# A change to a kernel

A Trainium2 kernel in Tile. Each change is traced through the code before it is run; then its result is given, and at the end why.

## The inputs

From the reference program:

~~~python
D_MODEL = 1024
BATCH = 1
SEQ = 2048
DEPTH = 1
ATTN_HEADS = 8
HEAD_DIM = 64
ATTN_WIDTH = ATTN_HEADS * HEAD_DIM
GMLP_GROUPS = 4
GMLP_GROUP_DIM = 128
GMLP_WIDTH = GMLP_GROUPS * GMLP_GROUP_DIM
MIX_WIDTH = ATTN_WIDTH + GMLP_WIDTH
IN_WIDTH = 3 * ATTN_WIDTH + 2 * GMLP_WIDTH
CHUNK = 128
WINDOW_DILATIONS = ((128, 1), (512, 4), (2048, 16))
BLOCK = 128
D_FF = 4 * D_MODEL
EPS = 1e-6
kernel_name = "hybrid_dilated_attn_gmlp_block"
_first_inputs = setup_inputs
_narrow_inputs = setup_inputs
_drawn_inputs = setup_inputs
def setup_inputs(seed: int = 0) -> dict:
    key = jax.random.key(seed)
    ks = jax.random.split(key, 16)
    f32 = jnp.float32
    def nrm(k, shape, scale):
        return jax.random.normal(k, shape, f32) * scale
    L = DEPTH
    return {
        "x": jax.random.normal(ks[0], (BATCH, SEQ, D_MODEL), f32),
        "norm1_g": 1.0 + nrm(ks[1], (L, D_MODEL), 0.02),
        "w_in": nrm(ks[2], (L, D_MODEL, IN_WIDTH), D_MODEL ** -0.5),
        "q_norm_g": 1.0 + nrm(ks[3], (L, HEAD_DIM), 0.02),
        "k_norm_g": 1.0 + nrm(ks[4], (L, HEAD_DIM), 0.02),
        "ln_v_g": 1.0 + nrm(ks[5], (L, GMLP_GROUPS, GMLP_GROUP_DIM), 0.02),
        "ln_v_b": nrm(ks[6], (L, GMLP_GROUPS, GMLP_GROUP_DIM), 0.02),
        "w_spatial": nrm(ks[7], (L, GMLP_GROUPS, CHUNK, CHUNK), CHUNK ** -0.5),
        "b_spatial": 1.0 + nrm(ks[8], (L, GMLP_GROUPS, CHUNK), 0.1),
        "attn_out_g": 1.0 + nrm(ks[9], (L, ATTN_WIDTH), 0.02),
        "gmlp_out_g": 1.0 + nrm(ks[10], (L, GMLP_WIDTH), 0.02),
        "w_out": nrm(ks[11], (L, MIX_WIDTH, D_MODEL), MIX_WIDTH ** -0.5),
        "norm2_g": 1.0 + nrm(ks[12], (L, D_MODEL), 0.02),
        "w_ff1": nrm(ks[13], (L, D_MODEL, D_FF), D_MODEL ** -0.5),
        "w_ff2": nrm(ks[14], (L, D_FF, D_MODEL), D_FF ** -0.5),
    }
def setup_inputs(seed=0):
    import zlib
    import numpy as np
    out = dict(_first_inputs(seed))
    spreads = {}
    factors = {'q_norm_g': 4.551,
     'k_norm_g': 5.818,
     'ln_v_g': 8.0,
     'ln_v_b': 8.0,
     'attn_out_g': 5.419,
     'gmlp_out_g': 5.092,
     'norm2_g': 3.817}
    for name, (base, spread) in spreads.items():
        noise = np.random.default_rng([zlib.crc32(name.encode()), seed]).standard_normal(out[name].shape)
        drawn = base * np.exp(spread * noise) if base else spread * noise
        out[name] = __import__('jax').numpy.asarray(drawn.astype(out[name].dtype))
    for name, factor in factors.items():
        out[name] = (out[name] * factor).astype(out[name].dtype)
    return out
def setup_inputs(seed=0):
    out = dict(_narrow_inputs(seed))
    wider = {'ln_v_g': 4.29, 'ln_v_b': 4.1, 'b_spatial': 3.53, 'attn_out_g': 3.97, 'gmlp_out_g': 3.99}
    for name, times in wider.items():
        mean = out[name].mean()
        out[name] = (mean + times * (out[name] - mean)).astype(out[name].dtype)
    return out
def setup_inputs(seed=0):
    import zlib
    import numpy as np
    out = dict(_drawn_inputs(seed))
    spreads = {}
    factors = {}
    for name, (base, spread) in spreads.items():
        noise = np.random.default_rng([zlib.crc32(name.encode()), seed]).standard_normal(out[name].shape)
        drawn = base * np.exp(spread * noise) if base else spread * noise
        out[name] = __import__('jax').numpy.asarray(drawn.astype(out[name].dtype))
    for name, factor in factors.items():
        out[name] = (out[name] * factor).astype(out[name].dtype)
    return out
~~~

## The kernel

This version passes the check below. Parts that the changes do not touch are left out, as marked.

~~~python
from contextlib import ExitStack
import concourse.bass as bass
import concourse.tile as tile
from concourse import mybir
from concourse.masks import make_identity
from concourse._compat import with_exitstack
F32 = mybir.dt.float32
F32R = mybir.dt.float32r
AF = mybir.ActivationFunctionType
ALU = mybir.AluOpType
AX = mybir.AxisListType
PSUM = bass.MemoryType.PSUM
DRAM = bass.MemoryType.DRAM
P = 128
S = 2048
D = 1024
H = 8
HD = 64
AW = H * HD
GW = 512
NG = 4
DFF = 4096
EPS = 1e-6
NT = S // P
KD = D // P
VW = 2 * HD + 2
NEG = -30000.0
@with_exitstack
# ... lines 29 to 48 left out
):
# ... lines 50 to 55 left out
    out = out[0]
    f32 = lambda t: t.bitcast(F32)
    const = ctx.enter_context(tc.tile_pool(name="const", bufs=1))
    dram = ctx.enter_context(tc.tile_pool(name="dram", bufs=1, space=DRAM))
    qt_d = dram.tile([H, P, S], F32, name="qt_d")
    kt_d = dram.tile([H, P, S], F32, name="kt_d")
    v_d = dram.tile([H, S, VW], F32, name="v_d")
    mx_d = dram.tile([H, S], F32, name="mx_d")
    rd_d = dram.tile([H, S], F32, name="rd_d")
    ge_d = dram.tile([2, P, GW], F32, name="ge_d")
    at_d = dram.tile([AW, S], F32, name="at_d")
    x1_d = [dram.tile([512, D], F32, name=f"x1_d{b}") for b in range(S // 512)]
    ident = const.tile([P, P], F32, name="ident")
    make_identity(nc, ident)
    expo = const.tile([P, 8], F32, name="expo")
    nc.vector.memset(expo, -0.5)
    ones_c = const.tile([P, 1], F32, name="ones_c")
    nc.vector.memset(ones_c, 1.0)
    g1 = const.tile([P, KD], F32, name="g1")
    nc.scalar.dma_start(g1, norm1_g[0].rearrange("(k p) -> p k", p=P))
    def split_sb(dst_hi, dst_lo, raw, scale=None):
        if scale is None:
            nc.scalar.activation(dst_hi, raw, AF.Copy)
            nc.vector.tensor_tensor(dst_lo, raw, f32(dst_hi), ALU.subtract)
        else:
            nc.scalar.activation(dst_hi, raw, AF.Copy, scale=scale)
            nc.vector.scalar_tensor_tensor(dst_lo, raw, scale, f32(dst_hi), ALU.mult, ALU.subtract)
    def split_ps(dst_hi, dst_lo, ps):
        nc.scalar.activation(dst_hi, ps, AF.Copy)
        nc.vector.tensor_tensor(dst_lo, ps, f32(dst_hi), ALU.subtract)
    def inv_rms(dst, ssq, n):
        nc.vector.tensor_scalar(dst, ssq, 1.0 / n, EPS, ALU.mult, ALU.add)
        nc.gpsimd.tensor_tensor(dst, dst, expo[: dst.shape[0], : dst.shape[1]], ALU.pow)
    def inv_rms_n(pool, dst, ssq, n, name):
        w = dst.shape[1]
        t = pool.tile([P, 2, w], F32, tag=name, name=name, bufs=4)
        v, a = t[:, 0, :], t[:, 1, :]
        nc.vector.tensor_scalar(v, ssq, 1.0 / n, EPS, ALU.mult, ALU.add)
        nc.scalar.activation(dst, v, AF.Sqrt)
        nc.vector.reciprocal(dst, dst)
        nc.vector.tensor_tensor(a, dst, dst, ALU.mult)
        nc.vector.scalar_tensor_tensor(a, v, -0.5, a, ALU.mult, ALU.mult)
        nc.vector.scalar_tensor_tensor(dst, a, 1.5, dst, ALU.add, ALU.mult)
    def gemm3(ps, pairs):
        n = len(pairs)
        for i, (ah, al, bh, bl) in enumerate(pairs):
            nc.tensor.matmul(ps, ah, bh, start=(i == 0), stop=False)
            nc.tensor.matmul(ps, ah, bl, start=False, stop=False)
            nc.tensor.matmul(ps, al, bh, start=False, stop=(i == n - 1))
    def load_x_t(pool, pst, t, nx=3, nxt=2, newton=False):
        xt = pool.tile([P, D], F32, tag="xt", name="xt", bufs=nx)
        nc.sync.dma_start(xt, x[t * P : (t + 1) * P, :])
        ss = pool.tile([P, 2], F32, tag="xss", name="xss", bufs=4)
        xn = pool.tile([P, D], F32, tag="xn", name="xn", bufs=1)
        nc.scalar.activation(xn, xt, AF.Square, accum_out=ss[:, 0:1])
# ... lines 111 to 115 left out
        xh = pool.tile([P, KD, P], F32R, tag="xh", name="xh", bufs=nxt)
        xl = pool.tile([P, KD, P], F32R, tag="xl", name="xl", bufs=nxt)
        transpose_split(pst, xn, xh, xl)
        return xt, xh, xl
    def transpose_split(pst, src, dh, dl):
        n = src.shape[1] // P
        for k0 in range(0, n, 4):
            ps = pst.tile([P, 4, P], F32, tag="tr", name="ps_tr")
            for k in range(k0, k0 + 4):
                nc.tensor.transpose(ps[:, k - k0, :], src[:, k * P : (k + 1) * P], ident)
            split_ps(dh[:, k0 : k0 + 4, :], dl[:, k0 : k0 + 4, :], ps)
    wgp = tc.tile_pool(name="wgp", bufs=1, reuse_waits="tile")
    wgp_pool = wgp.__enter__()
    def wg_tiles():
        hi = [wgp_pool.tile([P, 512], F32R, tag=f"zh{k}", name=f"zh{k}") for k in range(KD)]
        lo = [wgp_pool.tile([P, 512], F32R, tag=f"zl{k}", name=f"zl{k}") for k in range(KD)]
        return hi, lo
    wg = {}
    def sweep1():
        with ExitStack() as st:
            wp = st.enter_context(tc.tile_pool(name="w1p", bufs=1, reuse_waits="tile"))
            xp = st.enter_context(tc.tile_pool(name="x1p", bufs=2, reuse_waits="tile"))
            pst = st.enter_context(tc.tile_pool(name="ps_t1", bufs=2, space=PSUM, reuse_waits="tile"))
            psm = st.enter_context(tc.tile_pool(name="ps_m1", bufs=4, space=PSUM, reuse_waits="tile"))
            pss = st.enter_context(tc.tile_pool(name="ps_s1", bufs=2, space=PSUM, reuse_waits="tile"))
            mask_po = wp.tile([P, 2, P], F32, name="mask_po")
            mask_op = wp.tile([P, 2, P], F32, name="mask_op")
# ... lines 143 to 147 left out
            gq = wp.tile([P, 2], F32, name="gq")
# ... lines 149 to 152 left out
            gqk = wp.tile([P, 1], F32, name="gqk")
            nc.vector.scalar_tensor_tensor(gqk, gq[:, 0:1], HD ** -0.5, gq[:, 1:2], ALU.mult, ALU.mult)
            zh, zl = wg_tiles()
            wh = [zh] + [[wp.tile([P, AW], F32R, name=f"wh{c}_{k}") for k in range(KD)] for c in (1, 2)]
            wl = [zl] + [[wp.tile([P, AW], F32R, name=f"wl{c}_{k}") for k in range(KD)] for c in (1, 2)]
            vts = []
            for i in range(2):
                vt = wp.tile([P, H, VW], F32R, name=f"vt{i}")
                nc.gpsimd.memset(f32(vt[:, :, HD : HD + 2]), 1.0)
                vts.append(vt)
            mrow = wp.tile([H, S], F32, name="mrow")
            xs = [None] * NT
            xs[0] = load_x_t(xp, pst, 0, nx=2, newton=True)
            with tc.tile_pool(name="stg", bufs=6, reuse_waits="tile") as stg:
                for c in range(3):
                    for k0 in range(0, KD, 2):
                        raw = stg.tile([P, 2, AW], F32, tag="wraw", name="wraw")
# ... lines 170 to 174 left out
            sp = st.enter_context(tc.tile_pool(name="s1", bufs=2, reuse_waits="tile"))
            kring = sp.tile([P, NG, 1024], F32R, name="kring", bufs=1)
            def normed(ps):
                sq = sp.tile([P, AW], F32, tag="sq", name="sq", bufs=1)
                nc.scalar.activation(sq, ps, AF.Square)
                ss = sp.tile([P, 2, H], F32, tag="qss", name="qss", bufs=4)
                nc.vector.tensor_reduce(ss[:, 0, :], sq.rearrange("p (h d) -> p h d", d=HD), axis=AX.X, op=ALU.add)
                inv_rms_n(sp, ss[:, 1, :], ss[:, 0, :], HD, "qnw")
                qn = sp.tile([P, AW], F32, tag="qn", name="qn", bufs=2)
# ... lines 184 to 188 left out
                )
                return qn
            def transposed(qn, gain, hi, lo):
                pt = pst.tile([P, 4, P], F32, tag="tr", name="ps_tr")
                for j in range(4):
                    nc.tensor.transpose(pt[:, j, :], qn[:, j * P : (j + 1) * P], ident)
                if gain is None:
                    split_ps(hi, lo, pt)
                else:
                    nc.scalar.activation(hi, pt, AF.Copy, scale=gain)
                    nc.vector.scalar_tensor_tensor(lo, pt, gain, f32(hi), ALU.mult, ALU.subtract)
            def store_t(dst, part, src, toks):
                for hh in range(2):
                    nc.sync.dma_start(
                        dst[hh::2, part * HD : (part + 1) * HD, toks].rearrange("h d t -> d h t"),
                        f32(src[hh * HD : (hh + 1) * HD]),
                    )
            def maxima(m, units, pool=pss, tag="sc"):
                for i in range(0, len(units), 2):
                    ps = pool.tile([P, 2, 256], F32, tag=tag, name="ps_sc")
                    for j, (qv, kv, mk, col) in enumerate(units[i : i + 2]):
                        n = mk.shape[1]
                        nc.tensor.matmul(ps[:, j, :n], qv, kv, start=True, stop=True)
                        jk = sp.tile([P, 256], F32, tag="jk", name="jk")
                        nc.vector.tensor_tensor_reduce(
                            jk[:, :n], ps[:, j, :n], mk, 1.0, -3e38, ALU.add, ALU.max, accum_out=m[:, col : col + 1]
                        )
            mk_own = mask_op[:, 0, :]
            mk_po = mask_po.rearrange("p b i -> p (b i)")
            mk_op = mask_op.rearrange("p b i -> p (b i)")
            def max1(t, qhi):
                tg, pos = t % 4, t % 8
                m1 = sp.tile([P, H], F32, tag="m1", name="m1")
                units = []
                for h in range(H):
                    pr, hh = divmod(h, 2)
                    rows = slice(hh * HD, (hh + 1) * HD)
                    if t == 0:
                        kv, mk = kring[rows, pr, 0:P], mk_own
                    elif pos == 0:
                        kv, mk = kring[rows, pr, :].rearrange("p (b i) -> p b i", i=P)[:, 0::7, :], mk_op
                    else:
                        kv, mk = kring[rows, pr, (pos - 1) * P : (pos + 1) * P], mk_po
                    units.append((qhi[rows, pr, tg * P : (tg + 1) * P], kv, mk, h))
                maxima(m1, units)
                return m1
            def fold1(t, m1):
                pt = pst.tile([P, 4, P], F32, tag="tr", name="ps_tr")
                nc.tensor.transpose(pt[:H, 0, :], m1, ident)
                nc.vector.tensor_copy(mrow[:, t * P : (t + 1) * P], pt[:H, 0, :])
            def max4(G, m4, qhi, heads, *where):
                half = G % 2
                units = []
                for h in heads:
                    pr, hh = divmod(h, 2)
# ... lines 244 to 251 left out
            def fold4(G, m4):
                pt = pst.tile([P, 4, P], F32, tag="tr", name="ps_tr")
                for r in range(4):
                    nc.tensor.transpose(pt[:H, r, :], m4[:, r * H : (r + 1) * H], ident)
                mv = mrow[:, G * 512 : (G + 1) * 512].rearrange("p (i r) -> p r i", r=4)
                nc.vector.tensor_tensor(mv, pt[:H], mv, ALU.max)
# ... lines 258 to 260 left out
            def behind(t, qn, kn, step):
                G, tg = divmod(t, 4)
                if step == 0:
                    if tg == 0:
                        qhis[G] = sp.tile([P, NG, 512], F32R, tag="qhi", name="qhi")
                    los["q"] = sp.tile([P, NG, P], F32R, tag="qlo", name="qlo")
                    los["k"] = sp.tile([P, NG, P], F32R, tag="klo", name="klo")
# ... lines 268 to 279 left out
                else:
                    fold1(t, los["m1"])
                    if tg == 3:
                        m4s[G] = sp.tile([P, 4 * H], F32, tag="m4", name="m4")
            def late4(t, n):
                G = t // 4 - 1
                if G < 0 or G not in m4s:
                    return
                tg = t % 4
                max4(G, m4s[G], qhis[G], range(tg * 2, tg * 2 + 2))
                if tg == 3:
                    fold4(G, m4s.pop(G))
            last = None
            gsrc = w_in[:, 3 * AW + GW : 3 * AW + 2 * GW]
            for t in range(NT):
# ... lines 295 to 298 left out
                for c in range(3):
                    ps = psm.tile([P, AW], F32, tag="mm", name="ps_mm")
# ... lines 301 to 309 left out
                    if t == NT - 1 and c == 0:
                        wg["h"], wg["l"] = wg_tiles()
                        for k in range(KD):
                            raw = sp.tile([P, AW], F32, tag="graw", name="graw", bufs=2)
# ... lines 314 to 318 left out
            for t in (NT - 2, NT - 1):
                _, xh, xl = xs[t]
                ps = psm.tile([P, AW], F32, tag="mm", name="ps_mm")
                gemm3(ps, [(xh[:, k, :], xl[:, k, :], wg["h"][k], wg["l"][k]) for k in range(KD)])
                ge = sp.tile([P, GW], F32, tag="ge", name="ge")
                nc.scalar.activation(ge, ps, AF.Copy)
                nc.scalar.dma_start(ge_d[t - NT + 2], ge)
            behind(NT - 1, *last, 1)
            behind(NT - 1, *last, 2)
            G = NT // 4 - 1
# ... lines 329 to 331 left out
    def attention():
        with ExitStack() as st:
            cp = st.enter_context(tc.tile_pool(name="acp", bufs=1, reuse_waits="tile"))
            sp = st.enter_context(tc.tile_pool(name="a1", bufs=2, reuse_waits="tile"))
            pss = st.enter_context(tc.tile_pool(name="ps_as", bufs=4, space=PSUM, reuse_waits="tile"))
            pso = st.enter_context(tc.tile_pool(name="ps_ao", bufs=3, space=PSUM, reuse_waits="tile"))
            psm = st.enter_context(tc.tile_pool(name="ps_am", bufs=1, space=PSUM, reuse_waits="tile"))
            mq = cp.tile([P, P], F32, name="mq")
            nc.gpsimd.memset(mq, 0.0)
            nc.gpsimd.affine_select(mq, mq, [[-1, P]], ALU.is_ge, NEG, base=0, channel_multiplier=1)
            mk1 = cp.tile([P, 2, 256], F32, name="mk1")
            mk4 = cp.tile([P, 2, 4, 64], F32, name="mk4")
            mk4e = cp.tile([P, 384], F32, name="mk4e")
            mk16 = cp.tile([P, 4, P], F32, name="mk16")
            nc.gpsimd.memset(mk1, 0.0)
            nc.gpsimd.affine_select(mk1, mk1, [[0, 2], [1, 256]], ALU.is_ge, NEG, base=0, channel_multiplier=-1)
            nc.gpsimd.affine_select(mk1, mk1, [[0, 2], [-1, 256]], ALU.is_ge, NEG, base=P, channel_multiplier=1)
            nc.gpsimd.memset(mk4, 0.0)
            nc.gpsimd.affine_select(mk4, mk4, [[0, 2], [1, 4], [4, 64]], ALU.is_ge, NEG, base=0, channel_multiplier=-1)
            nc.gpsimd.affine_select(mk4, mk4, [[0, 2], [-1, 4], [-4, 64]], ALU.is_ge, NEG, base=P, channel_multiplier=1)
            nc.gpsimd.tensor_copy(mk4e[:, 0:256], mk4[:, 0, :, :].rearrange("p c i -> p (c i)"))
            nc.gpsimd.tensor_copy(mk4e[:, 256:384].rearrange("p (c i) -> p c i", c=4), mk4[:, 0, :, 0:32])
            for j in range(4):
                nc.gpsimd.tensor_copy(mk16[:, j, :], mk1[:, 0, 0:P])
            m1f = mk1.rearrange("p a b -> p (a b)")
            m4f = mk4.rearrange("p a c i -> p (a c i)")
            m16f = mk16.rearrange("p a i -> p (a i)")
            k2s = []
            for i in range(2):
                k2 = cp.tile([HD + 1, S], F32R, name=f"k2_{i}")
                nc.gpsimd.memset(f32(k2[HD : HD + 1, :]), 1.0)
                k2s.append(k2)
            def prepare(h):
                ks = sp.tile([P, S], F32R, tag="ks", name="ks")
                qh = sp.tile([P, S], F32R, tag="qh", name="qh")
                q2 = sp.tile([HD + 1, S], F32R, tag="q2", name="q2")
                k2 = k2s[h % 2]
                nc.sync.dma_start(f32(qh[0:HD, :]), qt_d[h, 0:HD, :])
                nc.sync.dma_start(f32(ks), kt_d[h])
                nc.sync.dma_start(f32(qh[HD:P, :]), qt_d[h, 0:HD, :])
                nc.sync.dma_start(f32(q2[0:HD, :]), qt_d[h, HD:P, :])
                nc.sync.dma_start(f32(k2[0:HD, :]), kt_d[h, 0:HD, :])
                m14 = sp.tile([P, 16], F32, tag="m14", name="m14")
                nc.scalar.dma_start(m14, mx_d[h].rearrange("(i r) -> i r", r=16))
                v1 = sp.tile([P, 16, VW], F32R, tag="v1", name="v1", bufs=1)
                v4 = sp.tile([P, 4, 4, VW], F32R, tag="v4", name="v4")
                v16 = sp.tile([P, 16, VW], F32R, tag="v16", name="v16")
                nc.sync.dma_start(f32(v4), v_d[h].rearrange("(b i r) c -> i b r c", i=P, r=4))
                nc.sync.dma_start(f32(v16), v_d[h].rearrange("(i r) c -> i r c", r=16))
                nc.sync.dma_start(f32(v1), v_d[h].rearrange("(b i) c -> i b c", i=P))
                m16 = sp.tile([P, 16], F32, tag="m16", name="m16")
                for r0 in range(0, 16, 4):
                    ps = psm.tile([P, 4, P], F32, tag="mx", name="ps_mx")
                    for j in range(4):
                        r = r0 + j
                        nc.tensor.matmul(ps[:, j, :], qh[:, r::16], ks[:, r::16], start=True, stop=True)
                        jk = sp.tile([P, P], F32, tag="jka", name="jka")
                        nc.vector.tensor_tensor_reduce(
                            jk, ps[:, j, :], mq, 1.0, -3e38, ALU.add, ALU.max, accum_out=m16[:, r : r + 1]
                        )
                nm = sp.tile([P, 16], F32R, tag="nm", name="nm")
                nc.vector.tensor_tensor(m16, m16, m14, ALU.max)
                nc.vector.tensor_scalar(nm, m16, -1.0, None, ALU.mult)
                nc.sync.dma_start(f32(q2[HD : HD + 1, :]), f32(nm))
                return ks, qh, k2, q2, v1, v4, v16
            count = [0]
            def scores(units, msk):
                ps = pss.tile([P, 512], F32, tag="sc", name="ps_as")
                n = 0
                for ks, k2, qh, q2, w in units:
                    nc.tensor.matmul(ps[:, n : n + w], ks, qh, start=True, stop=False)
                    nc.tensor.matmul(ps[:, n : n + w], k2, q2, start=False, stop=True)
                    n += w
                e = sp.tile([P, 512], F32, tag="e", name="e", bufs=4)
                nc.vector.tensor_tensor(e[:, :n], ps[:, :n], msk[:, :n], ALU.add)
                nc.scalar.activation(e[:, :n], e[:, :n], AF.Exp)
                ph = sp.tile([P, 512], F32R, tag="ph", name="ph", bufs=6)
                pl = sp.tile([P, 512], F32R, tag="pl", name="pl", bufs=6)
                nc.scalar.activation(ph[:, :n], e[:, :n], AF.Copy)
                count[0] += 1
                eng = nc.vector if count[0] % 5 == 0 else nc.gpsimd
                eng.tensor_tensor(pl[:, :n], e[:, :n], f32(ph[:, :n]), ALU.subtract)
                return ph, pl
            def pv(o, v, ph, pl, first):
                nc.tensor.matmul(o[: HD + 1], v[:, 0 : HD + 1], ph, start=first, stop=False, skip_group_check=True)
                nc.tensor.matmul(o[: HD + 1], v[:, 0 : HD + 1], pl, start=False, stop=False, skip_group_check=True)
                nc.tensor.matmul(o[:HD], v[:, HD + 2 : VW], ph, start=False, stop=True, skip_group_check=True)
            def new_bank():
                return pso.tile([HD + 1, 512], F32, tag="o", name="ps_o")
            def head_jobs(h, T):
                ks, qh, k2, q2, v1, v4, v16 = T
                nacc = sp.tile([HD + 1, S], F32, tag="nacc", name="nacc")
                jobs = []
                banks = {}
                def pv1(b0, ph, pl):
                    c = 0
                    for b in (b0, b0 + 1):
                        g, w = divmod(b, 4)
                        parts = [(g, w, 2 if w < 3 else 1)]
                        if w == 3 and b < 15:
                            parts.append((g + 1, 0, 1))
                        for gg, ww, nb in parts:
                            first = gg not in banks
                            if first:
                                banks[gg] = new_bank()
                            n = nb * P
                            pv(banks[gg][:, ww * P : ww * P + n], v1[:, b, :], ph[:, c : c + n], pl[:, c : c + n], first)
                            c += n
                        if w == 3:
                            nc.scalar.activation(nacc[:, g * 512 : (g + 1) * 512], banks[g], AF.Copy)
                for b0 in range(0, 16, 2):
                    units = []
                    for b in (b0, b0 + 1):
                        w = 256 if b < 15 else 128
                        kk, qq = slice(b * P, (b + 1) * P), slice(b * P, b * P + w)
                        units.append((ks[:, kk], k2[:, kk], qh[:, qq], q2[:, qq], w))
                    jobs.append((units, m1f, lambda ph, pl, b0=b0: pv1(b0, ph, pl)))
                qhv = qh.rearrange("p (i c r) -> p r c i", c=4, r=4)
                q2v = q2.rearrange("p (i c r) -> p r c i", c=4, r=4)
                nv = nacc.rearrange("p (i c r) -> p r c i", c=4, r=4)
                def pv4(r, c0, ph, pl):
                    if c0 == 0:
                        banks["r"] = new_bank()
                    o = banks["r"].rearrange("p (c i) -> p c i", c=4)
                    col = 0
                    for cb in (c0, c0 + 1):
                        n = 64 if cb < 3 else 32
                        cs = slice(col, col + 4 * n)
                        pv(
                            o[:, :, 32 * cb : 32 * cb + n], v4[:, cb, r, :],
                            ph[:, cs].rearrange("p (c i) -> p c i", c=4),
                            pl[:, cs].rearrange("p (c i) -> p c i", c=4), cb == 0,
                        )
                        col += 4 * n
                def pv16(r, ph, pl):
                    o = banks["r"]
                    for c in range(4):
                        cs = slice(c * P, (c + 1) * P)
                        pv(o[:, cs], v16[:, 4 * c + r, :], ph[:, cs], pl[:, cs], False)
                    nc.vector.tensor_tensor(nv[:, r], o.rearrange("p (c i) -> p c i", c=4), nv[:, r], ALU.add)
                    if r == 3:
                        rd = sp.tile([P, 16], F32, tag="rd", name="rd")
                        nc.sync.dma_start(rd, nacc[HD : HD + 1, :])
                        nc.sync.dma_start(at_d[h * HD : (h + 1) * HD, :], nacc[:HD, :])
                        nc.vector.reciprocal(rd, rd)
                        nc.sync.dma_start(rd_d[h].rearrange("(i r) -> i r", r=16), rd)
                for r in range(4):
                    for c0 in (0, 2):
                        units = []
                        for cb in (c0, c0 + 1):
                            n = 64 if cb < 3 else 32
                            s0 = r + cb * 512
                            kk = slice(s0, s0 + 509, 4)
                            iv = slice(32 * cb, 32 * cb + n)
                            units.append((ks[:, kk], k2[:, kk], qhv[:, r, :, iv], q2v[:, r, :, iv], 4 * n))
                        jobs.append((units, m4f if c0 == 0 else mk4e, lambda ph, pl, r=r, c0=c0: pv4(r, c0, ph, pl)))
                    units = []
                    for c in range(4):
                        kk = slice(4 * c + r, None, 16)
                        units.append((ks[:, kk], k2[:, kk], qh[:, kk], q2[:, kk], P))
                    jobs.append((units, m16f, lambda ph, pl, r=r: pv16(r, ph, pl)))
                return jobs
            T = prepare(0)
            pend = []
            for h in range(H):
                jobs = head_jobs(h, T)
                if h + 1 < H:
                    T = prepare(h + 1)
                for units, msk, fin in jobs:
                    pend.append((fin, scores(units, msk)))
                    if len(pend) > 4:
                        f, a = pend.pop(0)
                        f(*a)
            for f, a in pend:
                f(*a)
    def sweep2():
        with ExitStack() as st:
            wp = st.enter_context(tc.tile_pool(name="w2p", bufs=1, reuse_waits="tile"))
            sp = st.enter_context(tc.tile_pool(name="s2", bufs=2, reuse_waits="tile"))
            pst = st.enter_context(tc.tile_pool(name="ps_t2", bufs=2, space=PSUM, reuse_waits="tile"))
            psm = st.enter_context(tc.tile_pool(name="ps_m2", bufs=5, space=PSUM, reuse_waits="tile"))
            psr = st.enter_context(tc.tile_pool(name="ps_r2", bufs=1, space=PSUM, reuse_waits="tile"))
            wuh = [[wp.tile([P, GW], F32R, name=f"wuh_{k}") for k in range(KD)], wg["h"]]
            wul = [[wp.tile([P, GW], F32R, name=f"wul_{k}") for k in range(KD)], wg["l"]]
            woh = [[wp.tile([P, 512], F32R, name=f"woh{c}_{k}") for k in range(KD)] for c in range(2)]
            wol = [[wp.tile([P, 512], F32R, name=f"wol{c}_{k}") for k in range(KD)] for c in range(2)]
            go = wp.tile([P, KD], F32, name="go")
            nc.scalar.dma_start(go[:, 0:4], attn_out_g[0].rearrange("(k p) -> p k", p=P))
            nc.scalar.dma_start(go[:, 4:8], gmlp_out_g[0].rearrange("(k p) -> p k", p=P))
            lng = wp.tile([P, GW], F32, name="lng")
            lnb = wp.tile([P, GW], F32, name="lnb")
            nc.scalar.dma_start(lng, ln_v_g.rearrange("o g c -> o (g c)").broadcast_to([P, GW]))
            nc.scalar.dma_start(lnb, ln_v_b.rearrange("o g c -> o (g c)").broadcast_to([P, GW]))
            bsp = wp.tile([P, NG], F32, name="bsp")
            nc.scalar.dma_start(bsp, b_spatial[0].rearrange("g t -> t g"))
            wsr = sp.tile([P, GW], F32, tag="gg", name="wsr", bufs=1)
# ... lines 528 to 532 left out
            wsh = wp.tile([P, NG, P], F32R, name="wsh")
            wsl = wp.tile([P, NG, P], F32R, name="wsl")
# ... lines 535 to 537 left out
            def load_w(hi, lo, src, gains):
                for k in range(KD):
                    raw = sp.tile([P, 512], F32, tag="wraw", name="wraw", bufs=3)
                    nc.sync.dma_start(raw, src[k * P : (k + 1) * P, :])
                    split_sb(hi[k], lo[k], raw, gains[:, k : k + 1])
# ... lines 543 to 545 left out
            def mixer(t):
                xt, xh, xl = xs[t]
                g = sp.tile([P, GW], F32, tag="gg", name="gg", bufs=1)
                if t < NT - 2:
                    pg = psm.tile([P, GW], F32, tag="mm", name="ps_mm")
# ... lines 551 to 555 left out
                st6 = sp.tile([P, NG, 6], F32, tag="st6", name="st6")
                mv = sp.tile([P, NG, 2], F32, tag="mv", name="mv")
                rs = sp.tile([P, NG], F32, tag="rs", name="rs")
# ... lines 559 to 568 left out
                gh = sp.tile([P, GW], F32R, tag="gh", name="gh", bufs=1)
                gl = sp.tile([P, GW], F32R, tag="gl", name="gl", bufs=1)
                split_sb(gh, gl, g)
                pu = psm.tile([P, GW], F32, tag="mm", name="ps_mm")
                gemm3(pu, [(xh[:, k, :], xl[:, k, :], wuh[0][k], wul[0][k]) for k in range(KD)])
                u = sp.tile([P, GW], F32, tag="uu", name="uu", bufs=1)
                nc.scalar.activation(u, pu, AF.Gelu_apprx_tanh)
                return u, gh, gl
            def gate(u, gh, gl):
                pz = psm.tile([P, NG, P], F32, tag="mm", name="ps_mm")
                m = sp.tile([P, GW], F32, tag="m", name="m", bufs=2)
# ... lines 580 to 582 left out
                for j in range(NG):
                    js = slice(j * P, (j + 1) * P)
                    nc.vector.scalar_tensor_tensor(m[:, js], pz[:, j, :], bsp[:, j : j + 1], u[:, js], ALU.add, ALU.mult)
                ms = sp.tile([P, 2], F32, tag="ms", name="ms")
                nc.scalar.activation(u, m, AF.Square, accum_out=ms[:, 0:1])
                inv_rms(ms[:, 1:2], ms[:, 0:1], GW)
                nc.vector.tensor_scalar(m, m, ms[:, 1:2], None, ALU.mult)
                return m
            def transpose_m(m):
                mh = sp.tile([P, NG, P], F32R, tag="mh", name="mh", bufs=2)
                ml = sp.tile([P, NG, P], F32R, tag="ml", name="ml", bufs=2)
                transpose_split(pst, m, mh, ml)
                return mh, ml
            def load_a(t):
                a = sp.tile([P, 4, P], F32, tag="a", name="a", bufs=2)
                nc.sync.dma_start(a, at_d[:, t * P : (t + 1) * P].rearrange("(k p) t -> p k t", p=P))
                rb = sp.tile([P, 4, P], F32, tag="rb", name="rb", bufs=2)
                for hh in range(2):
                    nc.sync.dma_start(
                        rb[hh * HD : (hh + 1) * HD],
                        rd_d[hh::2, t * P : (t + 1) * P].unsqueeze(0).broadcast_to([HD, 4, P]),
                    )
                nc.vector.tensor_tensor(a, a, rb, ALU.mult)
                ah = sp.tile([P, 4, P], F32R, tag="ah", name="ah", bufs=2)
                al = sp.tile([P, 4, P], F32R, tag="al", name="al", bufs=2)
                split_sb(ah, al, a)
                nc.scalar.activation(a, a, AF.Square)
                s1 = sp.tile([P, P], F32, tag="as1", name="as1", bufs=1)
                nc.vector.tensor_reduce(s1, a.rearrange("p k t -> p t k"), axis=AX.X, op=ALU.add)
                pr = psr.tile([P, 1], F32, tag="r", name="ps_r")
                nc.tensor.matmul(pr, s1, ones_c, start=True, stop=True)
                ra = sp.tile([P, 1], F32, tag="ra", name="ra")
                inv_rms(ra, pr, AW)
                return ah, al, ra
            def project(t, c, mh, ml, ah, al, ra):
                xt = xs[t][0]
                cs = slice(c * 512, (c + 1) * 512)
                pm = psm.tile([P, 512], F32, tag="mm", name="ps_mm")
                gemm3(pm, [(mh[:, k, :], ml[:, k, :], woh[c][4 + k], wol[c][4 + k]) for k in range(4)])
                nc.vector.tensor_tensor(xt[:, cs], pm, xt[:, cs], ALU.add)
                pa = psm.tile([P, 512], F32, tag="mm", name="ps_mm")
                gemm3(pa, [(ah[:, k, :], al[:, k, :], woh[c][k], wol[c][k]) for k in range(4)])
                nc.vector.scalar_tensor_tensor(xt[:, cs], pa, ra, xt[:, cs], ALU.mult, ALU.add)
                if c == 1:
                    nc.sync.dma_start(x1_d[t // 4][(t % 4) * P : (t % 4 + 1) * P, :], xt)
                    xs[t] = None
# ... lines 629 to 642 left out
    def mlp():
        TB = 1024
        NTB = TB // P
        NF = DFF // P
        CF = 2
        with ExitStack() as st:
            cp = st.enter_context(tc.tile_pool(name="f1", bufs=1, reuse_waits="tile"))
            sp = st.enter_context(tc.tile_pool(name="f2", bufs=2, reuse_waits="tile"))
            pst = st.enter_context(tc.tile_pool(name="ps_t3", bufs=2, space=PSUM, reuse_waits="tile"))
            ps1 = st.enter_context(tc.tile_pool(name="ps_f1", bufs=3, space=PSUM, reuse_waits="tile"))
            ps2 = st.enter_context(tc.tile_pool(name="ps_f2", bufs=3, space=PSUM, reuse_waits="tile"))
            hh = [cp.tile([P, KD, 512], F32R, name=f"hh{i}") for i in range(TB // 512)]
            hl = [cp.tile([P, KD, 512], F32R, name=f"hl{i}") for i in range(TB // 512)]
            g2 = cp.tile([P, D], F32, name="g2")
            nc.scalar.dma_start(g2, norm2_g.broadcast_to([P, D]))
            def load_w1(f):
                w1h = sp.tile([P, KD, P], F32R, tag="w1h", name="w1h")
                w1l = sp.tile([P, KD, P], F32R, tag="w1l", name="w1l")
                raw = sp.tile([P, D], F32, tag="wraw", name="w1r", bufs=2)
                r3 = raw.rearrange("p (k f) -> p k f", k=KD)
                nc.sync.dma_start(r3, w_ff1[:, f * P : (f + 1) * P].rearrange("(k p) f -> p k f", p=P))
                split_sb(w1h, w1l, r3)
                return w1h, w1l
            def load_w2(f):
                w2h = sp.tile([P, D], F32R, tag="w2h", name="w2h", bufs=4)
                w2l = sp.tile([P, D], F32R, tag="w2l", name="w2l", bufs=4)
                raw = sp.tile([P, D], F32, tag="wraw", name="w2r", bufs=2)
                nc.sync.dma_start(raw, w_ff2[f * P : (f + 1) * P, :])
                split_sb(w2h, w2l, raw)
                return w2h, w2l
            def ff1(f, w1h, w1l):
                fh = sp.tile([P, TB], F32R, tag="fh", name="fh", bufs=4)
                fl = sp.tile([P, TB], F32R, tag="fl", name="fl", bufs=4)
                for c in range(TB // 512):
                    cs = slice(c * 512, (c + 1) * 512)
                    ps = ps1.tile([P, 512], F32, tag="f1", name="ps_f1")
                    gemm3(ps, [(w1h[:, k, :], w1l[:, k, :], hh[c][:, k, :], hl[c][:, k, :]) for k in range(KD)])
                    r = sp.tile([P, 512], F32, tag="relu", name="relu")
                    nc.scalar.activation(r, ps, AF.Relu)
                    nc.gpsimd.tensor_tensor(r, r, r, ALU.mult)
                    split_sb(fh[:, cs], fl[:, cs], r)
                return fh, fl
            def ff2(t, acc, group):
                ts_ = slice(t * P, (t + 1) * P)
                for c in range(2):
                    cs = slice(c * 512, (c + 1) * 512)
                    ps = ps2.tile([P, 512], F32, tag="f2", name="ps_f2")
                    gemm3(ps, [(fh[:, ts_], fl[:, ts_], w2h[:, cs], w2l[:, cs]) for fh, fl, w2h, w2l in group])
                    nc.vector.tensor_tensor(acc[:, cs], ps, acc[:, cs], ALU.add)
            def prep(tb, t):
                gt = tb * NTB + t
                acc = sp.tile([P, D], F32, tag="acc", name="acc", bufs=NTB + 2)
                nc.sync.dma_start(acc, x1_d[gt // 4][(gt % 4) * P : (gt % 4 + 1) * P, :])
                ss = sp.tile([P, 2], F32, tag="ss", name="ss", bufs=4)
                hn = sp.tile([P, D], F32, tag="hn", name="hn", bufs=1)
                nc.scalar.activation(hn, acc, AF.Square, accum_out=ss[:, 0:1])
                inv_rms(ss[:, 1:2], ss[:, 0:1], D)
                nc.vector.scalar_tensor_tensor(hn, acc, ss[:, 1:2], g2, ALU.mult, ALU.mult)
                c, o = divmod(t * P, 512)
                transpose_split(pst, hn, hh[c][:, :, o : o + P], hl[c][:, :, o : o + P])
                return acc
# ... lines 704 to 733 left out
_INS = [
# ... lines 735 to 737 left out
_OUTS = [((1, S, D), "float32")]
def kernel(**inputs):
# ... lines 740 to 745 left out
    arrays, args = {}, []
    for name in _INS:
        a = _np.ascontiguousarray(inputs[name])
        arrays[f"in_{name}_dram"] = a
        args.append(nc.dram_tensor(f"in_{name}_dram", a.shape, _mybir.dt.from_np(a.dtype), kind="ExternalInput").ap())
    for i, (shape, dtype) in enumerate(_OUTS):
        dt = _mybir.dt.from_np(_np.dtype(dtype))
        args.append(nc.dram_tensor(f"out_{i}_dram", shape, dt, kind="ExternalOutput").ap())
# ... lines 754 to 759 left out
~~~

## The check

Each version is built for the chip and then run in the instruction-level simulator with its race detector on. The run must end, and the outputs must be finite and agree with the reference within bounds. A version can fail by a data race, a semaphore race, a deadlock, NaN or inf, wrong values, a read of memory that it has not written, or a refusal by the build. The simulator fills memory that was never written with NaN and refuses most reads of bytes that still belong to an earlier tile. Tile gives a tile its slot at its first write; tiles of one tag take their slots in the order in which the code first writes them, while other ready work may be reordered; a deadlock over slots is found when the kernel is built. The race detector takes semaphore waits and drains, with what follows from them, as order. Queue order serves between TensorE's matmuls and transposes, except in the row-tile case below; on another engine it does not order a compute instruction's write after an earlier compute instruction's read, whatever the distance. It also counts as data races, when nothing orders them, two engines on one PSUM bank and 32-partition quadrant, reads included; two matmuls from different row tiles of one tiling mode into one bank and quadrant; and two Pool instructions in which different Q7 cores both read or both write the same 16 partitions, the cores being counted from each operand's start partition. A wait on an engine's compute instruction covers its earlier compute instructions. Most reads of SBUF or PSUM bytes last written under another tensor's name are refused, padding included.

## Change 1, to the kernel above

~~~diff
--- before.py
+++ after.py
@@ -25,6 +25,19 @@
 KD = D // P
 VW = 2 * HD + 2
 NEG = -30000.0
+PD, PB, EB, LOD, LOL, EVL = 5, 7, 4, 5, 1, 0
+def EV1(act, dve):
+    return lambda o, i: act.activation(o, i, AF.Copy)
+MXAT = (8, 10, 12, 14)
+V1B = 2
+class InOrder:
+    def __init__(self, tc, engine):
+        self.tc, self.engine = tc, engine
+    def __getattr__(self, name):
+        op = getattr(self.engine, name)
+        def run(*args, **kwargs):
+            return self.tc.keep_in_program_order(op(*args, **kwargs))
+        return run
 @with_exitstack
 def tile_hybrid_block(
     ctx: ExitStack,
@@ -62,6 +75,7 @@
     v_d = dram.tile([H, S, VW], F32, name="v_d")
     mx_d = dram.tile([H, S], F32, name="mx_d")
     rd_d = dram.tile([H, S], F32, name="rd_d")
+    de_d = dram.tile([H, S], F32, name="de_d")
     ge_d = dram.tile([2, P, GW], F32, name="ge_d")
     at_d = dram.tile([AW, S], F32, name="at_d")
     x1_d = [dram.tile([512, D], F32, name=f"x1_d{b}") for b in range(S // 512)]
@@ -207,8 +221,9 @@
                 for i in range(0, len(units), 2):
                     ps = pool.tile([P, 2, 256], F32, tag=tag, name="ps_sc")
                     for j, (qv, kv, mk, col) in enumerate(units[i : i + 2]):
+                        nc.tensor.matmul(ps[:, j, : mk.shape[1]], qv, kv, start=True, stop=True)
+                    for j, (qv, kv, mk, col) in enumerate(units[i : i + 2]):
                         n = mk.shape[1]
-                        nc.tensor.matmul(ps[:, j, :n], qv, kv, start=True, stop=True)
                         jk = sp.tile([P, 256], F32, tag="jk", name="jk")
                         nc.vector.tensor_tensor_reduce(
                             jk[:, :n], ps[:, j, :n], mk, 1.0, -3e38, ALU.add, ALU.max, accum_out=m[:, col : col + 1]
@@ -220,7 +235,7 @@
                 tg, pos = t % 4, t % 8
                 m1 = sp.tile([P, H], F32, tag="m1", name="m1")
                 units = []
-                for h in range(H):
+                for h in (0, 2, 1, 3, 4, 6, 5, 7):
                     pr, hh = divmod(h, 2)
                     rows = slice(hh * HD, (hh + 1) * HD)
                     if t == 0:
@@ -336,6 +351,7 @@
             pss = st.enter_context(tc.tile_pool(name="ps_as", bufs=4, space=PSUM, reuse_waits="tile"))
             pso = st.enter_context(tc.tile_pool(name="ps_ao", bufs=3, space=PSUM, reuse_waits="tile"))
             psm = st.enter_context(tc.tile_pool(name="ps_am", bufs=1, space=PSUM, reuse_waits="tile"))
+            pe, act, dve, pool = (InOrder(tc, e) for e in (nc.tensor, nc.scalar, nc.vector, nc.gpsimd))
             mq = cp.tile([P, P], F32, name="mq")
             nc.gpsimd.memset(mq, 0.0)
             nc.gpsimd.affine_select(mq, mq, [[-1, P]], ALU.is_ge, NEG, base=0, channel_multiplier=1)
@@ -373,49 +389,61 @@
                 nc.sync.dma_start(f32(k2[0:HD, :]), kt_d[h, 0:HD, :])
                 m14 = sp.tile([P, 16], F32, tag="m14", name="m14")
                 nc.scalar.dma_start(m14, mx_d[h].rearrange("(i r) -> i r", r=16))
-                v1 = sp.tile([P, 16, VW], F32R, tag="v1", name="v1", bufs=1)
+                v1 = sp.tile([P, 16, VW], F32R, tag="v1", name="v1", bufs=V1B)
                 v4 = sp.tile([P, 4, 4, VW], F32R, tag="v4", name="v4")
                 v16 = sp.tile([P, 16, VW], F32R, tag="v16", name="v16")
                 nc.sync.dma_start(f32(v4), v_d[h].rearrange("(b i r) c -> i b r c", i=P, r=4))
                 nc.sync.dma_start(f32(v16), v_d[h].rearrange("(i r) c -> i r c", r=16))
                 nc.sync.dma_start(f32(v1), v_d[h].rearrange("(b i) c -> i b c", i=P))
                 m16 = sp.tile([P, 16], F32, tag="m16", name="m16")
-                for r0 in range(0, 16, 4):
+                def group(r0):
                     ps = psm.tile([P, 4, P], F32, tag="mx", name="ps_mx")
                     for j in range(4):
                         r = r0 + j
-                        nc.tensor.matmul(ps[:, j, :], qh[:, r::16], ks[:, r::16], start=True, stop=True)
-                        jk = sp.tile([P, P], F32, tag="jka", name="jka")
-                        nc.vector.tensor_tensor_reduce(
-                            jk, ps[:, j, :], mq, 1.0, -3e38, ALU.add, ALU.max, accum_out=m16[:, r : r + 1]
-                        )
-                nm = sp.tile([P, 16], F32R, tag="nm", name="nm")
-                nc.vector.tensor_tensor(m16, m16, m14, ALU.max)
-                nc.vector.tensor_scalar(nm, m16, -1.0, None, ALU.mult)
-                nc.sync.dma_start(f32(q2[HD : HD + 1, :]), f32(nm))
-                return ks, qh, k2, q2, v1, v4, v16
+                        pe.matmul(ps[:, j, :], qh[:, r::16], ks[:, r::16], start=True, stop=True)
+                    def reduce():
+                        for j in range(4):
+                            jk = sp.tile([P, P], F32, tag="jka", name="jka")
+                            dve.tensor_tensor_reduce(
+                                jk, ps[:, j, :], mq, 1.0, -3e38, ALU.add, ALU.max, accum_out=m16[:, r0 + j : r0 + j + 1]
+                            )
+                        if r0 == 12:
+                            nm = sp.tile([P, 16], F32R, tag="nm", name="nm")
+                            dve.tensor_tensor(m16, m16, m14, ALU.max)
+                            dve.tensor_scalar(nm, m16, -1.0, None, ALU.mult)
+                            nc.sync.dma_start(f32(q2[HD : HD + 1, :]), f32(nm))
+                    return reduce
+                return (ks, qh, k2, q2, v1, v4, v16), group
             count = [0]
             def scores(units, msk):
                 ps = pss.tile([P, 512], F32, tag="sc", name="ps_as")
                 n = 0
                 for ks, k2, qh, q2, w in units:
-                    nc.tensor.matmul(ps[:, n : n + w], ks, qh, start=True, stop=False)
-                    nc.tensor.matmul(ps[:, n : n + w], k2, q2, start=False, stop=True)
+                    pe.matmul(ps[:, n : n + w], ks, qh, start=True, stop=False)
+                    pe.matmul(ps[:, n : n + w], k2, q2, start=False, stop=True)
                     n += w
-                e = sp.tile([P, 512], F32, tag="e", name="e", bufs=4)
-                nc.vector.tensor_tensor(e[:, :n], ps[:, :n], msk[:, :n], ALU.add)
-                nc.scalar.activation(e[:, :n], e[:, :n], AF.Exp)
-                ph = sp.tile([P, 512], F32R, tag="ph", name="ph", bufs=6)
-                pl = sp.tile([P, 512], F32R, tag="pl", name="pl", bufs=6)
-                nc.scalar.activation(ph[:, :n], e[:, :n], AF.Copy)
+                e = sp.tile([P, 512], F32, tag="e", name="e", bufs=EB)
+                dve.tensor_tensor(e[:, :n], ps[:, :n], msk[:, :n], ALU.add)
+                act.activation(e[:, :n], e[:, :n], AF.Exp)
+                ph = sp.tile([P, 512], F32R, tag="ph", name="ph", bufs=PB)
+                pl = sp.tile([P, 512], F32R, tag="pl", name="pl", bufs=PB)
+                act.activation(ph[:, :n], e[:, :n], AF.Copy)
                 count[0] += 1
-                eng = nc.vector if count[0] % 5 == 0 else nc.gpsimd
-                eng.tensor_tensor(pl[:, :n], e[:, :n], f32(ph[:, :n]), ALU.subtract)
+                if count[0] % LOD == 0:
+                    later.append([LOL, lambda: dve.tensor_tensor(pl[:, :n], e[:, :n], f32(ph[:, :n]), ALU.subtract)])
+                else:
+                    pool.tensor_tensor(pl[:, :n], e[:, :n], f32(ph[:, :n]), ALU.subtract)
                 return ph, pl
+            later = []
+            def due(everything=False):
+                now = [x for x in later if everything or x[0] <= 0]
+                later[:] = [[n - 1, f] for n, f in later if not (everything or n <= 0)]
+                for _, f in now:
+                    f()
             def pv(o, v, ph, pl, first):
-                nc.tensor.matmul(o[: HD + 1], v[:, 0 : HD + 1], ph, start=first, stop=False, skip_group_check=True)
-                nc.tensor.matmul(o[: HD + 1], v[:, 0 : HD + 1], pl, start=False, stop=False, skip_group_check=True)
-                nc.tensor.matmul(o[:HD], v[:, HD + 2 : VW], ph, start=False, stop=True, skip_group_check=True)
+                pe.matmul(o[: HD + 1], v[:, 0 : HD + 1], ph, start=first, stop=False, skip_group_check=True)
+                pe.matmul(o[: HD + 1], v[:, 0 : HD + 1], pl, start=False, stop=False, skip_group_check=True)
+                pe.matmul(o[:HD], v[:, HD + 2 : VW], ph, start=False, stop=True, skip_group_check=True)
             def new_bank():
                 return pso.tile([HD + 1, 512], F32, tag="o", name="ps_o")
             def head_jobs(h, T):
@@ -438,7 +466,7 @@
                             pv(banks[gg][:, ww * P : ww * P + n], v1[:, b, :], ph[:, c : c + n], pl[:, c : c + n], first)
                             c += n
                         if w == 3:
-                            nc.scalar.activation(nacc[:, g * 512 : (g + 1) * 512], banks[g], AF.Copy)
+                            later.append([EVL, lambda g=g: EV1(act, dve)(nacc[:, g * 512 : (g + 1) * 512], banks[g])])
                 for b0 in range(0, 16, 2):
                     units = []
                     for b in (b0, b0 + 1):
@@ -468,13 +496,12 @@
                     for c in range(4):
                         cs = slice(c * P, (c + 1) * P)
                         pv(o[:, cs], v16[:, 4 * c + r, :], ph[:, cs], pl[:, cs], False)
-                    nc.vector.tensor_tensor(nv[:, r], o.rearrange("p (c i) -> p c i", c=4), nv[:, r], ALU.add)
-                    if r == 3:
-                        rd = sp.tile([P, 16], F32, tag="rd", name="rd")
-                        nc.sync.dma_start(rd, nacc[HD : HD + 1, :])
-                        nc.sync.dma_start(at_d[h * HD : (h + 1) * HD, :], nacc[:HD, :])
-                        nc.vector.reciprocal(rd, rd)
-                        nc.sync.dma_start(rd_d[h].rearrange("(i r) -> i r", r=16), rd)
+                    def finish():
+                        dve.tensor_tensor(nv[:, r], o.rearrange("p (c i) -> p c i", c=4), nv[:, r], ALU.add)
+                        if r == 3:
+                            nc.sync.dma_start(de_d[h : h + 1, :], nacc[HD : HD + 1, :])
+                            nc.sync.dma_start(at_d[h * HD : (h + 1) * HD, :], nacc[:HD, :])
+                    later.append([EVL, finish])
                 for r in range(4):
                     for c0 in (0, 2):
                         units = []
@@ -491,19 +518,26 @@
                         units.append((ks[:, kk], k2[:, kk], qh[:, kk], q2[:, kk], P))
                     jobs.append((units, m16f, lambda ph, pl, r=r: pv16(r, ph, pl)))
                 return jobs
-            T = prepare(0)
+            T, group = prepare(0)
+            for r0 in range(0, 16, 4):
+                group(r0)()
             pend = []
             for h in range(H):
                 jobs = head_jobs(h, T)
                 if h + 1 < H:
-                    T = prepare(h + 1)
-                for units, msk, fin in jobs:
+                    T, group = prepare(h + 1)
+                for i, (units, msk, fin) in enumerate(jobs):
                     pend.append((fin, scores(units, msk)))
-                    if len(pend) > 4:
+                    due()
+                    if len(pend) > PD:
                         f, a = pend.pop(0)
                         f(*a)
+                    if h + 1 < H and i in MXAT:
+                        later.append([0, group(4 * MXAT.index(i))])
             for f, a in pend:
                 f(*a)
+                due()
+            due(True)
     def sweep2():
         with ExitStack() as st:
             wp = st.enter_context(tc.tile_pool(name="w2p", bufs=1, reuse_waits="tile"))
@@ -593,6 +627,10 @@
                 ml = sp.tile([P, NG, P], F32R, tag="ml", name="ml", bufs=2)
                 transpose_split(pst, m, mh, ml)
                 return mh, ml
+            rden = wp.tile([P, H, 16], F32, name="rden")
+            nc.scalar.dma_start(rden, de_d.rearrange("h (i r) -> i h r", r=16))
+            nc.vector.reciprocal(rden, rden)
+            nc.scalar.dma_start(rd_d.rearrange("h (i r) -> i h r", r=16), rden)
             def load_a(t):
                 a = sp.tile([P, 4, P], F32, tag="a", name="a", bufs=2)
                 nc.sync.dma_start(a, at_d[:, t * P : (t + 1) * P].rearrange("(k p) t -> p k t", p=P))
~~~

### Trace

1. The hunks in order.
- Constants `PD, PB, EB, LOD, LOL, EVL = 5, 7, 4, 5, 1, 0`, `EV1`, `MXAT`, `V1B = 2`, class `InOrder`.
- New DRAM tile `de_d` [8, 2048].
- `maxima`: both matmuls of a pair precede both reductions; PSUM tag `sc`.
- `max1`: heads run 0,2,1,3,4,6,5,7.
- `attention`: proxies `pe, act, dve, pool`; `v1` gets 2 buffers; `prepare` returns `group`, whose reductions are deferred (tag `mx`, 1 bank); `ph`/`pl` get 7 buffers; every fifth `pl` is deferred; evacuations to `nacc` are deferred; tag `rd` goes.
- Main loop: `due()`, PD 5, groups at i = 8, 10, 12, 14.
- `sweep2`: `rden` [128, 8, 16] reads `de_d`, takes the reciprocal, writes `rd_d`.

2. `maxima`. `ps` is [P, 2, 256] fp32, 2048 bytes, one bank. Formerly a same-bank reduction stood between the two matmuls; now they are adjacent. Operands with `rows = slice(hh * HD, ...)` use K = 64 from partition 0 or 64, hence two row tiles. The Trainium skill's PSUM page says different row tiles may not access one bank at the same time, and queue order does not cover that here. Does a pair mix `hh`? Max1 pairs are (0,2), (1,3), (4,6), (5,7), with hh = 0, 1, 0, 1. Each pair shares a row tile. Column `h` travels with the unit, so `m1[:, h]` still gets its own head. Consecutive pairs use different tiles, and a reused slot follows its readers.

3. Does `max4` mix them? Its inner lines 244 to 251 are left out. Printed: `for h in heads:` is outermost, heads are 2tg and 2tg+1, and `fold4` reads `m4[:, r * H : (r + 1) * H]` for r = 0..3. Thus each head fills four columns; listed under its head iteration, they make two whole pairs with one `hh`. The printed lines show no mixed pair. The unseen body is not guessed further.

4. `group` and the one `mx` bank. At i = 8 of head h, four matmuls fill 4 × 128 columns, each with its own `start=True`; that clears bits but not data, and the column ranges are disjoint, so earlier columns survive. The returned `reduce` enters `later` with 0 and runs in `due()` at i = 9. The next group comes at i = 10, and so on; r0 = 12 at i = 14 reduces at i = 15, writes `nm` and the q2 row. Scores for h+1 begin after i = 19. Both operands have K = 128, one row tile. For head 0, `group(r0)()` runs each in full. `reduce` closes over that call's `ps` and `r0`, and over that `prepare`'s `m16`, `m14`, `q2`. Nothing reads a stale name.

5. The deferred `pl`. Is it written before `pv` reads it? `count` is 5 at job 4: the entry has value 1; the `due()` of that iteration lowers it to 0; that of job 5 runs it. Job 4 is popped at job 9, when six are pending. There are 20 jobs a head, 160 in all; job 159 is also deferred. After the loop five remain, 155..159; `f(155)` then `due()` writes `pl(159)`, ahead of `f(159)`. The lambda's `n`, `e`, `ph`, `pl` belong to one `scores` call. No pop sees an unwritten `pl`.

6. Slots under program order. `e` has 4: `e(8)` needs `e(4)`, whose last reader, the deferred subtract, is issued at job 5. `ph(7)` needs `ph(0)`, popped at job 5. `pl` first writes go 0,1,2,3,5,4,6,...: the eighth reuses job 0; the twelfth (job 11) reuses job 4, popped at job 9. The thirteenth (job 12) reuses job 5, popped at job 10. Each release is earlier in program order than the write that needs it, so keeping engine order adds no cycle here.

7. Output banks, 3 in `pso`. Job 1 creates bank 1 and queues bank 0's copy; the next `due()` issues it. Job 3 holds banks 1 and 2. Job 7 closes bank 3. Job 10 queues `finish` for r = 0, run before job 11 asks for another bank. At most two are live. Does `finish` see the wrong `r` or `o`? Both are local to that `pv16` call. The `g=g` default fixes the copy's column, and `banks[g]` is never reassigned within a head. Job 7's copy precedes job 10's `finish`, so `nacc` is fully written before the add.

8. Heads 0 to 1. Job 19 of head 0 is popped at i = 4 of head 1; its `finish` runs at i = 5, storing `de_d` and `at_d`. `prepare(2)` comes at the start of head 1: `v16` and `v4` have 2 slots and wait on head 0's `pv`, popped in i = 0..4 of head 1; those need no data of head 2. Its matmuls come only at i = 8. At the end, `f(159)` queues the last `finish` and the following `due()` issues it. All eight heads reach `de_d`.

9. `rden`. Does `de_d` hold every byte first? Each head writes [1, 2048] from `nacc[HD : HD + 1, :]`. The load rearranges `h (i r) -> i h r` with i = 128, r = 16, matching [128, 8, 16]; the store uses the inverse placement, so `rd_d[h, t]` is the reciprocal of `de_d[h, t]`. `load_a` is defined after these lines, so its reads are traced after the store; Tile tracks the DRAM tiles as data dependences. Reciprocal on VectorE is fp32 in SBUF. The DMA touches no PSUM.

10. SBUF in `attention`, bytes per partition. `ks`, `qh`, `q2`: 49,152. `v1`, `v4`, `v16`: 3 × 2 × 8,320 = 49,920. `e` 8,192; `ph`, `pl` 28,672; `nacc` 16,384; `jka` 1,024; `m14`, `m16`, `nm` 384. Sum 153,728. `acp`: 512 + 2,048 + 2,048 + 1,536 + 2,048 + 16,384 = 24,576. `wgp`: 32,768. Const: 512 + 32 + 4 + 32 = 580. Total 211,652 against about 208 KiB; about 1,200 spare. Rounding small tiles up to 128 bytes gives 212,352, which still fits. Tag `rd` is gone. In `sweep2` growth is 512 bytes; its total cannot be formed, because parts are left out.

11. PSUM in attention stays 4 + 3 + 1 = 8 banks. Pool subtracts span 128 partitions from 0 in every operand, so cores match, and none touches PSUM. VectorE reads `ps` once per instruction. `keep_in_program_order` is a builder call not printed; nothing shown contradicts it.

12. No fault follows from the printed lines. The riskiest access is the pair of adjacent K = 64 matmuls in one bank, closed by `for h in (0, 2, 1, 3, 4, 6, 5, 7)`; the second risk is the space margin of about 1,200 bytes. The forecast is a pass, with residual doubt on the unseen `max4` lines and the builder call.

Verdict before the run: it passes the check (chance of passing: 82 in 100).

### Result

The version passed the check.

## Why change 1 passed

A near version failed with a data race:

~~~text
PsumBankConflict: PSUM bank conflict (core 0): PE WRITE(ps_sc_540) and the earlier PE WRITE(ps_sc_540) both use PSUM bank 6, partitions 0-31, and nothing orders them: the earlier instruction is PE instruction #153 and engine PE is only synchronized with PE instructions through #128. PSUM collision: two Tensor Engine matmuls from different row tiles (stationary operands at SBUF partitions 0 and 64, tiling mode 64x128) write the same PSUM bank quadrant (partitions 0-127 and 0-127) without ordering. The PE array runs different row tiles of one tiling mode concurrently; on trn2 this is NRT error 1004 (PSUM_COLLISION) at 4 or more fp32 columns per matmul and silently wrong sums at 1-2 columns.
[cut]
~~~

From that version to this one (the hunks that bear on the fault; 11 others are left out):

~~~diff
--- before.py
+++ after.py
@@ -224,5 +236,5 @@
                 m1 = sp.tile([P, H], F32, tag="m1", name="m1")
                 units = []
-                for h in range(H):
+                for h in (0, 2, 1, 3, 4, 6, 5, 7):
                     pr, hh = divmod(h, 2)
                     rows = slice(hh * HD, (hh + 1) * HD)
~~~

The easiest place to break was `maxima`. It now issues both matmuls of a pair back to back into one `ps` tile of [P, 2, 256] fp32, 2048 bytes, one bank. In the kernel before the change, a VectorE reduction reading `ps` stood between them, and Tile's same-bank ordering made the second matmul wait for it.

`rows = slice(hh * HD, (hh + 1) * HD)` starts a K = 64 operand at partition 0 or 64, which selects the row tile. The near version differs here only by `for h in range(H):`, which pairs heads (0,1), (2,3) and so on, so each bank gets both row tiles. Its message names two writes of `ps_sc_540`, stationary operands "at SBUF partitions 0 and 64", with nothing ordering them. It does not print the heads; a pair built by `max1` is likely.

`for h in (0, 2, 1, 3, 4, 6, 5, 7):` gives pairs with `hh` 0, 1, 0, 1, so both matmuls of a bank share a row tile and queue order serves. Each unit carries `h` as its column, so `m1` is unchanged. The deciding rule, that different row tiles may not access one bank at the same time, is stated by the message and by the Trainium skill's PSUM page.

On a chip. No chip run of this version is shown, and a pass in the simulator leaves that open.

The trace in hindsight. Step 2 decided it: it worked out the pairs (0,2), (1,3), (4,6), (5,7) and their `hh`, and step 12 named the loop line as what closes the riskiest access. The recounts agree: 20 jobs a head, 155..159 pending after the loop, 153,728 + 24,576 + 32,768 + 580 = 211,652 bytes against about 208 KiB.

Step 3 rested on the left-out body of `max4`, and step 11 on `keep_in_program_order`, which is not printed. The pass settles both doubts for the check: no mixed pair was reported there, and the order calls built without a cycle. The narrow space margin also held.

To carry over. When a reordering puts matmuls with K = 64 operands next to each other in one PSUM bank, work out each operand's start partition: matmuls from row tiles 0 and 64 of one tiling mode into one bank and quadrant need an ordering that TensorE queue order does not give, such as the reader that formerly stood between them.
